# A change to a kernel

A Trainium2 kernel in raw Bass. Each change is traced through the code before it is run; then its result is given, and at the end why.

## The inputs

From the reference program:

~~~python
D_MODEL = 1024
BATCH = 1
SEQ = 256
DEPTH = 1
HEAD_DIM = 64
N_HEADS_FOX = 8
N_HEADS_DIL = 8
D_FOX = N_HEADS_FOX * HEAD_DIM
D_DIL = N_HEADS_DIL * HEAD_DIM
D_MIX = D_FOX + D_DIL
D_PROJ = 3 * D_FOX + 3 * D_DIL + N_HEADS_FOX
DIL_PATTERNS = ((128, 1), (512, 4), (2048, 16))
BLOCK = 128
ROPE_THETA = 10000.0
N_GROUPS = 4
EXPERTS_PER_GROUP = 8
N_EXPERTS = N_GROUPS * EXPERTS_PER_GROUP
TOP_K_INNER = 2
D_EXPERT = 512
EPS = 1e-6
NEG = -1e30
FORGET_BIAS_INIT = 3.0
DEPTH_2 = 2
GRID_W = 64
CTX_LEN = 256
N_DIFF_HEADS = 6
DIFF_HEAD_DIM = 64
DIFF_V_DIM = 2 * DIFF_HEAD_DIM
N_FOURIER_GROUPS = 4
FOURIER_GROUP_DIM = 64
ATTN_QK_W = N_DIFF_HEADS * 2 * DIFF_HEAD_DIM
ATTN_V_W = N_DIFF_HEADS * DIFF_V_DIM
FOURIER_W = N_FOURIER_GROUPS * FOURIER_GROUP_DIM
EVEN_IN_W = 2 * ATTN_QK_W + ATTN_V_W + FOURIER_W
EVEN_MIX_W = ATTN_V_W + FOURIER_W
CONV_K = 3
N_EXPERTS_2 = 16
EC_CAPACITY_FACTOR = 2
D_EXPERT_2 = 1024
ROPE_BASE = 10000.0
Q_BLOCK = 128
N_ODD = DEPTH_2 // 2
def setup_inputs(seed=0):
    out = dict(first_inputs(seed))
    for name, value in second_inputs(seed + 1).items():
        if name != "x":
            out[name + "_2"] = value
    return out
def setup_inputs(seed=0):
    import zlib
    import numpy as np
    out = dict(_drawn_inputs(seed))
    spreads = {}
    factors = {'q_norm_fox': 4.823,
     'k_norm_fox': 3.163,
     'q_norm_dil': 2.936,
     'k_norm_dil': 3.381,
     'out_norm_fox': 2.724,
     'out_norm_dil': 3.616,
     'b_router_group': 8.0,
     'b_router_expert': 4.656,
     'norm_mix_2': 5.848,
     'norm_ffn_2': 6.842,
     'attn_q_norm_2': 8.0,
     'attn_k_norm_2': 8.0,
     'lam_q1_2': 3.204,
     'lam_k1_2': 3.01,
     'lam_q2_2': 4.155,
     'lam_k2_2': 3.607,
     'attn_subln_2': 8.0}
    for name, (base, spread) in spreads.items():
        noise = np.random.default_rng([zlib.crc32(name.encode()), seed]).standard_normal(out[name].shape)
        drawn = base * np.exp(spread * noise) if base else spread * noise
        out[name] = __import__('jax').numpy.asarray(drawn.astype(out[name].dtype))
    for name, factor in factors.items():
        out[name] = (out[name] * factor).astype(out[name].dtype)
    return out
~~~

## The kernel

This version passes the check below. Parts that the changes do not touch are left out, as marked.

~~~python
from contextlib import ExitStack
import numpy as np
import concourse.bass as bass
from concourse import mybir
F32 = mybir.dt.float32
I32 = mybir.dt.int32
ALU = mybir.AluOpType
ACT = mybir.ActivationFunctionType
AX = mybir.AxisListType
P = 128
S = 256
T = S // P
D = 1024
KD = D // P
NC = 512
HD = 64
EPS = 1e-6
NEG = -1e30
SLOTS = 6
C = 32
E1, E2 = 32, 16
GE = 4
G1 = 4
PC = 7
ARENA = 12288
HEAD = 8192
UPPER = 4096
# ... lines 28 to 34 stand in the diff
class Mixture:
    def __init__(self, steps, ne, nf, nd, arrived, done, first, done0, k0, scale, shift, gate, fresh, stage):
        self.stage, self.lent = stage, LENT[stage]
        self.guests = GUESTS if stage == 1 else {}
# ... lines 39 to 45 left out
def rope_tables(ang, half):
    sign = np.where((np.arange(HD) // half) % 2 == 0, -1.0, 1.0)
    return np.cos(ang), np.sin(ang) * sign
def constants():
    p = np.arange(P)
    blocks = lambda a: a.reshape(T, P, -1).transpose(1, 0, 2).reshape(P, -1)
    q, k = np.arange(S)[:, None], np.arange(S)[None, :]
    d = q - k
    causal = np.where(d >= 0, 0.0, NEG)
    count = sum(((d >= 0) & (d % r == 0) & (d // r <= P)).astype(np.float64) for r in (1, 4, 16))
    dilated = np.where(count > 0, np.log(np.maximum(count, 1.0)), NEG)
    pos = np.arange(S, dtype=np.float32)
    inv = (1.0 / (np.float32(10000.0) ** (np.arange(0, HD, 2, dtype=np.float32) / np.float32(HD)))).astype(np.float32)
    a1 = pos[:, None] * inv[None, :]
    cos1, sin1 = rope_tables(np.concatenate([a1, a1], 1), HD // 2)
    nf = HD // 4
    inv2 = (np.float32(10000.0) ** (-np.arange(nf, dtype=np.float32) / np.float32(nf))).astype(np.float32)
    ar = np.floor(pos / HD).astype(np.float32)[:, None] * inv2
    ac = (pos % HD).astype(np.float32)[:, None] * inv2
    cos2, sin2 = rope_tables(np.concatenate([ar, ar, ac, ac], 1), nf)
    ws = 2 * np.pi * ((np.arange(S)[:, None] * np.arange(S)) % S) / S
    wd = 2 * np.pi * ((np.arange(HD)[:, None] * np.arange(HD)) % HD) / HD
    two = np.eye(2)
# ... lines 69 to 75 stand in the diff
        "chan": np.concatenate([np.kron(two, np.cos(wd)), np.kron(two, np.sin(wd))], 1),
        "dftc": blocks(np.cos(ws) / np.sqrt(S * HD)), "dfts": blocks(-np.sin(ws) / np.sqrt(S * HD)),
    }
    at, cols = {}, 0
    for name, a in parts.items():
        at[name] = (cols, a.shape[1])
        cols += a.shape[1]
    return at, np.concatenate([a.astype(np.float32) for a in parts.values()], 1)
CONST_AT, CONST = constants()
COLS = ["norm_mix", "norm_ffn", "out_norm", "norm_mix0", "norm_mix1", "norm_ffn0", "norm_ffn1", "subln", "c", "c_ctx",
        "b00", "b01", "b03", "b04", "b10", "b11", "b13", "b14", "conv0", "conv1", "conv2", "b_forget"]
ROWS = ["q_fox", "k_fox", "q_dil", "k_dil", "q_att", "k_att", "lam_q1", "lam_k1", "lam_q2", "lam_k2", "b_router"]
ROW_W = [HD] * 10 + [G1 + E1]
ROW_AT = dict(zip(ROWS, np.cumsum([0] + ROW_W[:-1]).tolist()))
# ... lines 90 to 99 left out
    items, at = [], {}
# ... lines 101 to 104 left out
        at[stage, n] = len(items)
# ... lines 106 to 112 left out
    after = [[], [(0, 0)], [], [(0, 1)], [(1, 0), (1, 1)], [(3, 0), (3, 1)]]
# ... lines 114 to 126 left out
    after = [[], [(2, 0)], [(2, 1), (4, 0)], [(4, 1)], [(5, 0), (5, 1)], [(6, 0), (6, 1), (7, 0), (7, 1)]]
# ... lines 128 to 135 left out
    after = [[(8, 0), (8, 1)], [(9, 0)], [(9, 1), (10, 0)], [(10, 1), (11, 0), (11, 1)], [], []]
# ... lines 137 to 146 left out
def transformer_blocks(nc, x, ctx_in, w_in, w_out, w_gate, w_up, w_down, ada_w, ada_b, attn_w_in, attn_w_out,
                       conv_w_in, conv_w_out, moe_w_gate, moe_w_up, moe_w_down, router, const_in, cols_in, rows_in, out):
    items, ITEM = plan_items()
    stack = ExitStack()
    with stack:
        def sb(name, shape, dt=F32):
            return stack.enter_context(nc.sbuf_tensor(name, shape, dt))
        def sem(name):
            return stack.enter_context(nc.semaphore(name))
        bank = [stack.enter_context(nc.psum_tensor(f"bank{i}", [P, NC], F32)) for i in range(8)]
        ring_all = sb("ring", [P, SLOTS, KD, NC])
        ring = [ring_all[:, i, :, :] for i in range(SLOTS)]
        n_const = CONST.shape[1]
        room = sb("room", [P, n_const + D + sum(ROW_W)])
        cb, ada_acc, rows = room[:, 0:n_const], room[:, n_const:n_const + D], room[:, n_const + D:]
        cols = sb("cols", [P, len(COLS), KD])
        router_sb = sb("router_sb", [P, KD, G1 + E1 + 2 * E2 + 8])
        low = sb("low", [P, 2 * T * D])
        xn = low[:, 0:T * D].rearrange("p (t d) -> p t d", d=D)
        hT = low[:, T * D:].rearrange("p (k s) -> p k s", s=S)
        h = sb("h", [P, T, D])
        gate_rows = sb("gate_rows", [P, 2, 2, D])
        gate_strips = sb("gate_strips", [P, QW])
# ... lines 170 to 178 stand in the diff
        arena_at = [0]
        def carve(*shape, at=None):
            n = int(np.prod(shape))
            if at is not None:
# ... lines 183 to 191 left out
        def const(name):
            a, n = CONST_AT[name]
            return cb[:, a:a + n]
        def row(name, n=HD):
            return rows[:, ROW_AT[name]:ROW_AT[name] + n]
        def col(name):
            return cols[:, COLS.index(name), :]
        ident = const("ident")
# ... lines 200 to 226 left out
        first_loaded, const_loaded, ctx_loaded, half_loaded = (sem(n + "_loaded") for n in ("first", "const", "ctx", "half"))
        rows_moved = [sem(f"rows_moved{t}") for t in range(T)]
        dve_chain, pool_chain = sem("dve_chain"), sem("pool_chain")
        chain_at = {"dve": 0}
        def dve_step(ins):
            chain_at["dve"] += 1
            ins.then_inc(dve_chain, 1)
            nc.vector.wait_ge(dve_chain, chain_at["dve"])
# ... lines 235 to 258 left out
        def norm_act(j, src, i, ready):
# ... lines 260 to 264 left out
            nc.scalar.activation(dst[:, 0, :], src[:, 0, :], ACT.Square, scale=float(D) ** -0.5, accum_out=ss[:, 0:1]).then_inc(sq_done[0], 1)
# ... lines 266 to 269 left out
        def norm_dve(j, src, i, ready):
# ... lines 271 to 275 left out
            nc.vector.tensor_tensor_reduce(out=dst[:, 1, :], in0=src[:, 1, :], in1=src[:, 1, :], scale=1.0 / D, scalar=EPS,
                                           op0=ALU.mult, op1=ALU.add, accum_out=ss[:, 1:2]).then_inc(sq_done[1], 1)
# ... lines 278 to 292 left out
        def keep_pe(n, b=0):
            for _ in range(n):
                nc.tensor.matmul(IDLE[b][:, 0:P], some, some, start=True, stop=True)
# ... lines 296 to 312 left out
        def tr_act(i, t, dst, scale, shift, banks=TR):
            nc.scalar.wait_ge(tr_done, 4 * i + 2 * t + 1)
            for k in range(4):
                bias = zero_col[:, 0:1] if shift is None else shift[:, k:k + 1]
# ... lines 317 to 319 left out
        def tr_dve(i, t, dst, scale, shift, banks=TR):
            nc.vector.wait_ge(tr_done, 4 * i + 2 * t + 2)
            for k in range(4, KD):
                bias = zero_col[:, 0:1] if shift is None else shift[:, k:k + 1]
# ... lines 324 to 378 left out
        def ada_use_dve(j, banks):
# ... lines 380 to 387 left out
            if sec == G_M:
# ... lines 389 to 391 left out
                dve.tensor_tensor(g[:, NC:D], g[:, NC:D], banks[1][:, :], ALU.add).then_inc(ada_used, 1)
# ... lines 393 to 404 left out
        def heads(name, units, sq, qn, tmp, first_ready, banks):
# ... lines 406 to 479 left out
            def gain_dve(u):
# ... lines 481 to 489 left out
                dve.tensor_tensor(view(qn[:, q % 2, 0:n]), view(banks[u % NB][:, 0:n]),
                                  r8.unsqueeze(2).broadcast_to([P, nh, HD]), ALU.mult).then_inc(qns, 1)
# ... lines 492 to 499 left out
                if un["rope"]:
                    dve.wait_ge(qgs, q + 1)
                    dve.tensor_tensor(view(qn[:, q % 2, 0:n]), view(sq[:, q % 2, 0:n]),
                                      un["rope"][0].unsqueeze(1).broadcast_to([P, nh, HD]), ALU.mult).then_inc(cosd, 1)
            def rot_pool(u):
# ... lines 505 to 508 left out
                _, sin, half = un["rope"]
# ... lines 510 to 601 left out
        sp_pr_pt = carve(6 * S)
# ... lines 603 to 636 left out
        def lambda_act():
            nc.scalar.wait_ge(lam_steps, 1)
            nc.scalar.activation(small[:, 12:14], small[:, 12:14], ACT.Exp).then_inc(lam_steps, 1)
# ... lines 640 to 653 left out
        def forget_sum_pe():
            nc.tensor.wait_ge(forget_steps, FG_COPIED)
            nc.tensor.matmul(FG, const("stack")[:, C - 8:C], fs, start=True, stop=True).then_inc(forget_steps, 1)
# ... lines 657 to 660 left out
        def forget_act():
            nc.scalar.wait_ge(forget_steps, FG_Z)
            nc.scalar.activation(fa[0:8, :], fa[0:8, :], ACT.Exp, scale=-1.0).then_inc(forget_steps, 1)
            nc.scalar.wait_ge(forget_steps, FG_EXP)
            nc.scalar.activation(fa[0:8, :], fa[0:8, :], ACT.Ln, bias=const("ones")[0:8, 0:1]).then_inc(forget_steps, 1)
# ... lines 666 to 686 left out
        def bias_dve(n):
            nc.vector.wait_ge(cb_mm, n + 1)
            for t in range(T):
                w = P * (t + 1)
                nc.vector.tensor_tensor((bias1 if t else bias0)[:, 2 * n:2 * n + 2, :],
                                        TR[n % 2][:, :].rearrange("p (h k) -> p h k", k=S)[:, :, 0:w],
                                        const(f"causal{t}").unsqueeze(1).broadcast_to([P, 2, w]), ALU.add).then_inc(cb_done, 1)
# ... lines 694 to 711 left out
        def max_dve(u):
# ... lines 713 to 720 left out
            bias = const(f"dilated{t}") if br else (bias1 if t else bias0)[:, hd, :]
            nc.vector.tensor_tensor_reduce(out=sp[:, u % 2, 0:w], in0=bank[2 + u % 2][:, 0:w], in1=bias, scale=-1.0, scalar=3e38,
                                           op0=ALU.add, op1=ALU.min, accum_out=negm[:, u:u + 1]).then_inc(at_m, 1)
        def exp_act(u):
# ... lines 725 to 729 left out
            nc.scalar.activation(pr[:, u % 2, 0:w], sp[:, u % 2, 0:w], ACT.Exp, bias=negm[:, u:u + 1], scale=-1.0,
                                 accum_out=lsum[:, u:u + 1]).then_inc(at_e, 1)
# ... lines 732 to 760 left out
        def out1_dve(g):
            dve = nc.vector
            t, br, _ = att1[8 * g]
            rl = small[:, 96:104]
            dve.wait_ge(at_v, 8 * (g + 1))
            dve.wait_ge(at_e, 8 * (g + 1))
            dve_step(nc.vector.reciprocal(rl, lsum[:, 8 * g:8 * g + 8]))
            nc.vector.tensor_tensor(h[:, t, br * NC:(br + 1) * NC].rearrange("p (h d) -> p h d", d=HD),
                                    bank[5][:, :].rearrange("p (h d) -> p h d", d=HD),
                                    rl.unsqueeze(2).broadcast_to([P, 8, HD]), ALU.mult).then_inc(at_o, 1)
        def out1_act(g):
            t, br, _ = att1[8 * g]
# ... lines 773 to 775 left out
            nc.scalar.activation(sq_junk[:, :], h[:, t, br * NC:(br + 1) * NC], ACT.Square,
                                 accum_out=small[:, 104 + g:105 + g]).then_inc(at_q, 1)
        out1_root = {}
        def out1_sum_dve(g):
            nc.vector.wait_ge(at_q, g + 1)
            sums_added(small[:, 104 + g:105 + g], NC)
            out1_root[g] = chain_at["sums"]
        def out1_norm_dve(g):
            t, br, _ = att1[8 * g]
            sl = h[:, t, br * NC:(br + 1) * NC]
            nc.vector.wait_ge(roots_done, out1_root[g])
            nc.vector.tensor_scalar(sl, sl, small[:, 108 + g:109 + g], float(NC) ** 0.5, ALU.mult, ALU.mult).then_inc(at_n, 1)
        def out1_pool(g):
# ... lines 789 to 805 stand in the diff
            return bank[4 if g == 3 and k >= 2 else 7][:, k * P:(k + 1) * P]
        def turn_out1_pe(g):
            pe = nc.tensor
            t, br, _ = att1[8 * g]
# ... lines 810 to 815 left out
            for k in range(4):
                last = nc.tensor.transpose(turned_out1(g, k), h[:, t, br * NC + k * P:br * NC + (k + 1) * P], ident)
            last.then_inc(on_tr, 1)
        def put_out1_act(g):
            t, br, _ = att1[8 * g]
            nc.scalar.wait_ge(on_tr, g + 1)
            for k in range(2 if g == 3 else 4):
                last = nc.scalar.activation(hT[:, 4 * br + k, t * P:(t + 1) * P], turned_out1(g, k), ACT.Identity,
                                            bias=zero_col[:, 0:1], scale=on_cols[:, 4 * br + k:4 * br + k + 1])
            last.then_inc(on_act, 1)
        def put_out1_dve(g):
            if g < 3:
                return
            t, br, _ = att1[8 * g]
# ... lines 830 to 895 left out
        def unit_gain_dve(n):
# ... lines 897 to 903 left out
            v.tensor_tensor(per_head(csq), per_head(ck[n]), row("k_att").unsqueeze(1).broadcast_to([P, 8, HD]), ALU.mult).then_inc(cu_gained, 1)
# ... lines 905 to 914 left out
        def ctx_load_act():
# ... lines 916 to 920 left out
            nc.scalar.dma_start(rows[:, c:c + 2 * HD], rows_in[:, c:c + 2 * HD].broadcast_to([P, 2 * HD])).then_inc(ctx_loaded, 16)
        def ctx_square_act():
            nc.scalar.wait_ge(ctx_loaded, 64)
            for t in range(T):
                nc.scalar.activation(ctx_junk, ctx_rows[t], ACT.Square, scale=float(D) ** -0.5, accum_out=ctx_ss[:, t:t + 1]).then_inc(ctx_sq, 1)
# ... lines 926 to 937 left out
        def ctx_turn_pe(t, e):
# ... lines 939 to 941 left out
            for b in range(2):
                for k in range(4 * b, 4 * b + 4):
                    last = nc.tensor.transpose(CT[b][:, (k % 4) * P:(k % 4 + 1) * P], ctx_rows[t][:, k::KD], ident)
                last.then_inc(ctx_tr, 1)
        def ctx_put_act(t):
# ... lines 947 to 949 left out
            for k in range(4):
                last = nc.scalar.activation(ctxT[:, k, t * P:(t + 1) * P], CT[0][:, k * P:(k + 1) * P], ACT.Identity,
                                            bias=mod_ctx[:, 0, k:k + 1], scale=mod_ctx[:, 1, k:k + 1])
# ... lines 953 to 964 left out
        def attend1(s):
# ... lines 966 to 970 left out
                yield "values", s - 3
            g, at = divmod(s - 10, 8)
            if g >= 0 and at < 3:
# ... lines 974 to 981 stand in the diff
            yield "proj", (0, 0, 4)
            yield "proj", (1, 0, 4)
            for u in range(6):
                yield "proj", (u, 4 if u < 2 else 0, KD)
                yield "sum", u
                if u:
                    yield "ada_add", 1
# ... lines 989 to 992 left out
                yield "ada_add", ADDS_EARLY[u] - (1 if u else 0)
                if u >= 2:
                    yield "tr", u - 2
            for u in range(6, 12):
# ... lines 997 to 1005 left out
                yield "ada_add", 2 if u < 8 else 1
                if u == 11:
                    yield "bias", 0
                    yield "bias", 1
                yield "proj", (u, 3, 6)
                yield from attend1(s + 1)
                yield "ada_add", 1 if u < 10 else 2
                if u > 6:
                    yield "tr", u - 1
                if u == 11:
                    yield "bias", 2
                    yield "bias", 3
# ... lines 1018 to 1020 left out
                yield "ada_add", 1
# ... lines 1022 to 1025 left out
            yield "out_norm", 3
            yield "turn_out", 3
            yield "out_mm", (0, 1, 0)
        def block1_pe():
# ... lines 1030 to 1039 stand in the diff
                elif what == "forget":
                    if i == 0:
                        forget_strips_pe()
                    elif i == 1:
# ... lines 1044 to 1053 left out
                elif what == "bias":
# ... lines 1055 to 1068 left out
        def load_gate_act(l):
            nc.scalar.dma_start(gate_rows[:, 1, 0, :], ada_b[l:l + 1, G_M * D:(G_M + 1) * D].broadcast_to([P, D])).then_inc(gate_loaded[l][0], 16)
        def load_strips_act(l):
            for j in range(4):
                at = G_F * D + j * QW
# ... lines 1074 to 1085 stand in the diff
                nc.scalar.activation(condT[:, :, c], col(name), ACT.Silu).then_inc(cond_done, 1)
            act.wait_ge(const_loaded, 48)
            lambda_act()
            for what, i in steps1():
# ... lines 1090 to 1103 left out
                    copy_act(i)
                elif what == "out":
                    out1_act(i)
                elif what == "turn_out":
# ... lines 1108 to 1114 stand in the diff
            for name in ("k_fox", "k_dil"):
                dve_step(nc.vector.tensor_scalar(row(name), row(name), float(HD) ** 0.5, None, ALU.mult))
            lambda_dve()
            w1 = router_sb[:, :, 0:G1 + E1]
            dve_step(nc.vector.tensor_tensor(w1, w1, col("norm_ffn").unsqueeze(2).broadcast_to([P, KD, G1 + E1]), ALU.mult))
            for what, i in steps1():
# ... lines 1121 to 1133 left out
                elif what == "ada_add":
# ... lines 1135 to 1137 left out
                elif what == "bias":
# ... lines 1139 to 1163 left out
        act_s = carve(KD, C)
        z_s = carve(QW)
        scaled = carve(T, GE * C)
        wselT = carve(2, S)
        assert arena_at[0] <= UPPER
        r_temps = [carve(T, E1, at=UPPER - 2 * S + n * T * E1) for n in range(6)]
        logits = carve(T, G1 + E1)
# ... lines 1171 to 1174 left out
        rankm, comb = (room[:, spare + n * T * E1:spare + (n + 1) * T * E1].rearrange("p (t e) -> p t e", e=E1) for n in range(2))
        assert spare + 2 * T * E1 <= n_const + D + ROW_AT["b_router"]
# ... lines 1177 to 1180 left out
        lg_mm, rt_act, rt_dve, rk_mm = sem("logits_mm"), sem("route_act"), sem("route_dve"), sem("rank_mm")
# ... lines 1182 to 1187 left out
        LG = [bank[1], bank[0]]
        shift_row = router_sb[:, 0, E2:2 * E2]
        def logits_pe(m, c0, n, banks):
            pe, i = nc.tensor, 2 * m + 1
# ... lines 1192 to 1199 stand in the diff
                    nc.tensor.matmul(LG[0][:, P:P + n], const("ones"), shift_row, start=True, stop=True)
                for k in range(KD):
                    last = nc.tensor.matmul(LG[t][:, 0:n], hT[:, k, t * P:(t + 1) * P], router_sb[:, k, c0:c0 + n],
                                            start=(k == 0), stop=(k == KD - 1))
                last.then_inc(lg_mm, 1)
# ... lines 1205 to 1212 stand in the diff
                nc.vector.wait_ge(norm_roots[t], 2 * m + 2)
                ins = nc.vector.scalar_tensor_tensor(logits[:, t, 0:n], LG[t][:, 0:n], rs[:, t:t + 1], extra, ALU.mult, ALU.add)
                dve_step(ins)
        def router_dve(l):
            v = nc.vector
            w = router_sb[:, :, G1 + E1 + l * E2:G1 + E1 + (l + 1) * E2]
            spent = router_sb[:, :, 0:E2]
            v.wait_ge(ada_used, job_at[6 * l + SC_F, 0] + 1)
            dve_step(v.tensor_tensor(spent, w, mod[:, l, 2, :].unsqueeze(2).broadcast_to([P, KD, E2]), ALU.mult))
            dve_step(v.tensor_reduce(shift_row, spent.rearrange("p k e -> p e k"), AX.X, ALU.add))
# ... lines 1223 to 1284 stand in the diff
            keep_pe(FILL[1])
        CAP = 2 * S // E2
        aff = r_temps[0][:, :, 0:E2]
        workT, maskT, slotT = (xgT[0:E2, 2 * n:2 * n + 2, :].rearrange("p a b -> p (a b)") for n in range(3))
# ... lines 1289 to 1332 stand in the diff
        y_closed = sem("y_closed")
        GU = [bank[0], bank[1]]
        SUMS, WT = bank[2], bank[3]
        XG = [bank[0], bank[1], bank[2], bank[3]]
# ... lines 1337 to 1354 left out
        for stage in (2, 3):
            at = ITEM["moe", stage - 1]
            for i in range(6 * E2):
# ... lines 1358 to 1394 left out
        def gather_act(M, k, g, r):
            for kk in range(0, KD, 2):
                nc.scalar.wait_ge(M.gathered, nth_group(M, KD * g + kk + 1, KD, r, k))
                bias = zero_col[:, 0:1] if M.shift is None else M.shift[:, kk:kk + 1]
                nc.scalar.activation(xgT[:, gathered_at(M, g) + kk, :], XG[kk % 4][:, 0:GE * C], ACT.Identity, bias=bias,
                                     scale=M.scale[:, kk:kk + 1]).then_inc(M.xg_act, 1)
        def gather_dve(M, k, g, r):
            v = nc.vector
            for kk in range(1, KD, 2):
                v.wait_ge(M.gathered, nth_group(M, KD * g + kk + 1, KD, r, k))
                bias = zero_col[:, 0:1] if M.shift is None else M.shift[:, kk:kk + 1]
                v.tensor_scalar(xgT[:, gathered_at(M, g) + kk, :], XG[kk % 4][:, 0:GE * C], M.scale[:, kk:kk + 1], bias,
                                ALU.mult, ALU.add).then_inc(M.xg_dve, 1)
        def select_dve(M, k, g, r, looped):
# ... lines 1409 to 1420 left out
            iota = const("iota").unsqueeze(1).unsqueeze(1).broadcast_to([P, T, GE, C])
            rank = rank.unsqueeze(3).broadcast_to([P, T, GE, C])
            v.tensor_tensor(four(scaled[:, :, :]), iota, rank, ALU.is_equal).then_inc(M.sel, 1)
            v.wait_ge(M.sel, nth_group(M, 2 * g + 1, 2, r, k))
            v.tensor_tensor(scaled[:, :, :], scaled[:, :, :], rs.unsqueeze(2).broadcast_to([P, T, GE * C]), ALU.mult).then_inc(M.sel, 1)
            v.tensor_tensor(four(wsel[:, b, :]), iota, rank, ALU.is_equal).then_inc(M.wsel, 1)
# ... lines 1427 to 1500 left out
        def down_pe(M, k, e, r):
# ... lines 1502 to 1506 left out
            for part in range(M.nd):
# ... lines 1508 to 1510 left out
                w = wait_moe_item(pe, M, i, r, k).rearrange("p (k n) -> p k n", n=D)
# ... lines 1512 to 1529 left out
        def back_pe(M, k, e, r):
# ... lines 1531 to 1533 left out
            for n, order in enumerate((((0, 0), (0, 2), (1, 1), (1, 3)), ((0, 1), (0, 3), (1, 0), (1, 2)))):
                if n:
                    pe.wait_ge(M.y, nth(M, 8 * e + 4, 8, r, k))
                for t, j in order:
                    rows_, at = slice(32 * j, 32 * j + 32), (j % 2) * QW
                    nc.tensor.matmul(Y[2 * t + j // 2][:, at:at + QW], wselT[rows_, e % 2, t * P:(t + 1) * P], z_s[rows_, :],
                                     start=(n == 0 and e == 0 and M.fresh), stop=(n == 1 and e == M.ne - 1 and M.gate is not None)).then_inc(M.y, 1)
# ... lines 1541 to 1574 left out
        def turn_act_dve(M, k, e, r):
            nc.vector.wait_ge(M.act, nth(M, e + 1, 1, r, k))
            nc.vector.transpose(act_s[:, 0:M.w // C, :].rearrange("p k c -> p (k c)"), silu_s[:, 0:M.w]).then_inc(M.a_turned, 1)
# ... lines 1578 to 1698 left out
        def pass_pool(M, k):
# ... lines 1700 to 1702 left out
            with pool.Fori(0, LOOPS) as r:
                for g in (2, 3):
# ... lines 1705 to 1708 left out
                    nc.gpsimd.tensor_copy(cm_g[:, b, :], comb[:, :, bass.ds(at, GE)]).then_inc(M.staged, 1)
        def load_expert(M, k, e, r, looped, src, free):
            def put(i, rows_):
# ... lines 1712 to 1714 left out
                if i in M.lent:
                    n = M.lent[i]
                    nc.sync.dma_start(lent[n].rearrange("p (k n) -> p k n", n=rows_.shape[2]), rows_).then_inc(lent_arrived[n], 16)
                    return
                slot = ring_place(M, i) % SLOTS
                nc.sync.dma_start(ring[slot][:, :, :].rearrange("p a b -> p (a b)").rearrange("p (k n) -> p k n", n=rows_.shape[2]),
                                  rows_).then_inc(M.arrived[slot], 16)
            def put_pair(i, rows_):
# ... lines 1723 to 1725 left out
                slots = ring_all[:, at % SLOTS:at % SLOTS + 2, :, :].rearrange("p s a b -> p (s a b)")
                nc.sync.dma_start(slots.rearrange("p (k n) -> p k n", n=rows_.shape[2]), rows_).then_inc(arrived[at % SLOTS], 16)
# ... lines 1728 to 1777 left out
        MX = Mixture(kind1, E1, 1, 1, [sem(f"more_arrived{i}") for i in range(SLOTS)], sem("more_item_done"), 0, 0, 1, col("norm_ffn"), None,
# ... lines 1779 to 1783 left out
        def more_passes(eng, passes, hint, one_pass, at_end=None):
            name = f"more_passes_{eng.engine.name}"
            eng.br_lt(passes, 1, on_true=name + "_none", on_false=name).branch_hint(hint)
            with nc.body(name, valid_engines=[eng.engine]):
                with eng.Fori(0, passes) as p:
                    one_pass(p)
                if at_end:
                    eng.wait_ge(MX.done, (passes * (MX.per * E1)))
# ... lines 1792 to 1794 left out
        def more_dve(p):
            nc.vector.tensor_scalar(rankm[:, :, :], rankm[:, :, :], -float(C), None, ALU.add).then_inc(shifted, 1)
# ... lines 1797 to 1928 left out
        def max2_dve(u):
            for m in range(2):
                w = 2 * u + m
                nc.vector.wait_ge(a2_s, w + 1)
                nc.vector.tensor_reduce(negm2[:, w:w + 1], bank[2 + m][:, :], AX.X, ALU.max, negate=True).then_inc(a2_m, 1)
        def exp2_act(u):
            for m in range(2):
# ... lines 1936 to 1939 left out
                nc.scalar.activation(pr2[w % 4], bank[2 + m][:, :], ACT.Exp, bias=negm2[:, w:w + 1],
                                     accum_out=lsum2[:, w:w + 1]).then_inc(a2_e, 1)
# ... lines 1942 to 1995 left out
        def out2_sum_dve(g):
            v = nc.vector
            _, nh = out2_rows(g)
# ... lines 1999 to 2009 left out
        def out2_norm_dve(g):
# ... lines 2011 to 2013 left out
            nc.vector.tensor_tensor(o, o, small[:, 216:216 + nh].unsqueeze(2).broadcast_to([P, nh, DV]), ALU.mult).then_inc(a2_o, 1)
# ... lines 2015 to 2338 left out
        def _(sp):
            for t in range(T):
                sp.dma_start(xn[:, t, :], x[0, t * P:(t + 1) * P, :]).then_inc(rows_moved[t], 16)
            sp.dma_start(cols[:, :, :], cols_in.rearrange("p (n k) -> p n k", k=KD)).then_inc(first_loaded, 16)
            sp.dma_start(ident, const_in[:, 0:P]).then_inc(first_loaded, 16)
            for half, landed in enumerate((half_loaded, arrived[0])):
                of = slice(4 * half, 4 * half + 4)
                first = w_in[0][:, items[0][1]:items[0][1] + NC].rearrange("(p k) n -> p k n", p=P)
                sp.dma_start(ring[0][:, of, :], first[:, of, :]).then_inc(landed, 16)
            sp.dma_start(router_sb[:, :, :], router.rearrange("(p k) n -> p k n", k=KD)).then_inc(const_loaded, 16)
            sp.dma_start(rows[:, :], rows_in.broadcast_to([P, sum(ROW_W)])).then_inc(const_loaded, 16)
# ... lines 2350 to 2362 left out
                sp.wait_ge(M2[1].y_added, 4 + 2 * (t + 1))
                sp.dma_start(out[0, t * P:(t + 1) * P, :], xn[:, t, :]).then_inc(rows_moved[t], 16)
            for t in range(T):
                sp.wait_ge(rows_moved[t], 32)
# ... lines 2367 to 2373 stand in the diff
            pass_pool(M1, 0)
            ctx_root_pool()
            for n in range(T):
# ... lines 2377 to 2383 left out
        def _(act):
# ... lines 2385 to 2402 left out
        def _(dve):
# ... lines 2404 to 2424 left out
        def _(pe):
# ... lines 2426 to 2478 left out
~~~

## The check

Each version is built for the chip and then run in the instruction-level simulator with its race detector on. The run must end, and the outputs must be finite and agree with the reference within bounds. A version can fail by a data race, a semaphore race, a deadlock, NaN or inf, wrong values, a read of memory that it has not written, or a refusal by the build. The simulator fills memory that was never written with NaN and refuses most reads of bytes that still belong to an earlier tile.

## Change 1, to the kernel above

~~~diff
--- before.py
+++ after.py
@@ -28,7 +28,7 @@
 QW = D // 4
 LENT = {0: {}, 1: {4: "room", 5: "arena", 6: "upper", 9: "gate_rows", 10: "low"},
         2: {4: "arena", 5: "upper", 6: "room", 9: "gate_rows", 10: "low"}, 3: {4: "upper", 5: "arena", 6: "room", 9: "gate_rows", 10: "low"}}
-FILL = (20, 5, 5, 25, 9, 22, 12, 7, 4, 9, 4)
+FILL = (8, 5, 5, 25, 25, 22, 12, 7, 4, 9)
 CTX_LOAD, CTX_TURN, UNITS, UNIT_TURN = 20, {21: 0, 22: 1}, {24: 0, 28: 1}, {25: 0, 26: 1}
 PAIRED = (4, 14)
 LAM_INIT = 0.8 - 0.6
@@ -69,7 +69,7 @@
     parts = {
         "ident": np.eye(P), "before": p[:, None] < p[None, :], "ones": np.ones((P, P)),
         "stack": p[:, None] % C == np.arange(C)[None, :],
-        "iota": np.repeat(np.arange(C)[None, :], P, 0),
+        "iota": np.repeat(1 + np.arange(C)[None, :], P, 0),
         "causal0": causal[:P, :P], "causal1": causal[P:, :],
         "dilated0": dilated[:P, :P], "dilated1": dilated[P:, :],
         "cos1": blocks(cos1), "sin1": blocks(sin1), "cos2": blocks(cos2), "sin2": blocks(sin2),
@@ -170,9 +170,8 @@
         mod = sb("mod", [P, 2, 4, KD])
         mod_ctx = sb("mod_ctx", [P, 2, KD])
         condT = sb("condT", [P, KD, 2])
-        columns = sb("columns", [P, 9 + KD + 1 + 1])
+        columns = sb("columns", [P, 9 + KD + 1])
         zero_col, minus_half, on_cols = columns[:, 0:1], columns[:, 1:9], columns[:, 9:10 + KD]
-        one_cell = columns[0:1, 10 + KD:11 + KD]
         small = sb("small", [P, 224])
         flag = sb("flag", [P, 1], I32)
         arena = sb("arena", [P, ARENA])
@@ -789,17 +788,20 @@
             root_pool(small[:, 108 + g:109 + g], small[:, 104 + g:105 + g])
         on_tr, on_act, on_dve = sem("on_tr"), sem("on_act"), sem("on_dve")
         on_steps = sem("on_loaded_and_turned")
-        on_row = sp_pr_pt[0:1, 0:D + P]
+        on_rows = sp_pr_pt[0:KD + 1, 0:P]
         sub_col = on_cols[:, KD:KD + 1]
+        def gain_rows_load_act():
+            a = COLS.index("out_norm") * KD
+            nc.scalar.dma_start(on_rows[0:KD, :].rearrange("k (q a) -> k q a", a=KD),
+                                cols_in[:, a:a + KD].rearrange("(k q) a -> k q a", k=KD)).then_inc(on_steps, 16)
+            a = COLS.index("subln") * KD
+            nc.scalar.dma_start(on_rows[KD:KD + 1, :].rearrange("k (q a) -> k q a", a=KD),
+                                cols_in[0:P // KD, a:a + KD].unsqueeze(0)).then_inc(on_steps, 16)
         def gain_cols_pe():
-            nc.tensor.wait_ge(on_steps, 16)
-            for k in range(KD + 1):
-                if k == KD:
-                    nc.tensor.wait_ge(first_loaded, 48)
-                last = nc.tensor.matmul(bank[3][:, k:k + 1], on_row[:, k * P:(k + 1) * P], one_cell, start=True, stop=True)
-            last.then_inc(on_steps, 1)
+            nc.tensor.wait_ge(on_steps, 32)
+            nc.tensor.matmul(bank[3][:, 0:KD + 1], on_rows, ident[0:KD + 1, 0:KD + 1], start=True, stop=True).then_inc(on_steps, 1)
         def gain_cols_dve():
-            nc.vector.wait_ge(on_steps, 17)
+            nc.vector.wait_ge(on_steps, 33)
             dve_step(nc.vector.tensor_copy(on_cols[:, :], bank[3][:, 0:KD + 1]))
             nc.vector.tensor_scalar(sub_col, sub_col, (1.0 - LAM_INIT) * float(2 * HD) ** 0.5, None, ALU.mult)
         def turned_out1(g, k):
@@ -974,8 +976,9 @@
                 yield ("out", "out_sum", "out_norm")[at], g
             for step in AFTER1.get(s, ()):
                 yield step
-            if 18 <= s < 24:
-                yield "ada_add", 1
+            if s in ADDS_LATE:
+                yield "ada_add", ADDS_LATE[s]
+        ADDS_LATE = {18: 1, 19: 3, 20: 2}
         ADDS_EARLY = (1, 2, 2, 2, 3, 2)
         def steps1():
             yield "strips", 0
@@ -1030,10 +1033,10 @@
             pe = nc.tensor
             pe.wait_ge(setup_done, 1)
             keep_pe(FILL[4])
-            gain_cols_pe()
-            keep_pe(FILL[10])
+            pe.wait_ge(first_loaded, 32)
             tr_pe(0, 0, xn_ready(0, 0), AB)
             tr_pe(0, 1, xn_ready(0, 1), own=True)
+            gain_cols_pe()
             for what, i in steps1():
                 if what == "proj":
                     h1["proj_pe"](*i)
@@ -1074,12 +1077,9 @@
                 nc.scalar.dma_start(gate_strips[32 * j:32 * j + 32, :], ada_b[l:l + 1, at:at + QW].broadcast_to([C, QW])).then_inc(gate_loaded[l][1], 16)
         def block1_act():
             act = nc.scalar
-            a = COLS.index("out_norm") * KD
-            act.dma_start(on_row[:, 0:D].rearrange("o (p k) -> o p k", k=KD), cols_in[:, a:a + KD].unsqueeze(0)).then_inc(on_steps, 16)
-            a = COLS.index("subln") * KD
-            act.dma_start(on_row[:, D:D + P].rearrange("o (p k) -> o p k", k=KD), cols_in[0:P // KD, a:a + KD].unsqueeze(0)).then_inc(first_loaded, 16)
+            gain_rows_load_act()
             norm_act(0, xn, 0, [(rows_moved[0], 16)])
-            act.wait_ge(first_loaded, 48)
+            act.wait_ge(first_loaded, 32)
             tr_act(0, 0, hT, col("norm_mix"), None, AB)
             tr_act(0, 1, hT, col("norm_mix"), None)
             for c, name in enumerate(("c", "c_ctx")):
@@ -1108,7 +1108,7 @@
                     put_out1_act(i)
         def block1_dve():
             norm_dve(0, xn, 0, [(rows_moved[1], 16)])
-            nc.vector.wait_ge(first_loaded, 48)
+            nc.vector.wait_ge(first_loaded, 32)
             tr_dve(0, 0, hT, col("norm_mix"), None, AB)
             tr_dve(0, 1, hT, col("norm_mix"), None)
             nc.vector.wait_ge(const_loaded, 48)
@@ -1192,8 +1192,7 @@
             for t in range(T):
                 if t:
                     tr_pe(i, t, out_ready(m, t), banks)
-                    if m == 1:
-                        keep_pe(FILL[7])
+                    keep_pe(FILL[7])
                 for s_, v in hT_ready(i, t):
                     pe.wait_ge(s_, v)
                 if m and t == 0:
@@ -1205,8 +1204,8 @@
         def logits_act(i, banks):
             for t in range(T):
                 raw_act(i, t, banks)
-        def logits_dve(m, n, extra):
-            for t in range(T):
+        def logits_dve(m, n, extra, only=None):
+            for t in range(T) if only is None else (only,):
                 nc.vector.wait_ge(lg_mm, 2 * m + t + 1)
                 if m and t == 0:
                     dve_step(nc.vector.tensor_copy(extra, LG[0][:, P:P + n]))
@@ -1223,62 +1222,64 @@
             dve_step(v.tensor_tensor(w, w, mod[:, l, 3, :].unsqueeze(2).broadcast_to([P, KD, E2]), ALU.mult))
         def bc(a, *shape):
             return a.broadcast_to([P, *shape])
-        def first_max_dve(z, iota, n, best, eq, idx):
+        TAKEN, UNLIKE = 1e30, 2e30
+        eq_g, pen_g, zg = r_temps[0][:, :, 0:G1], r_temps[0][:, :, G1:2 * G1], r_temps[0][:, :, 2 * G1:3 * G1]
+        first8, pair8 = r_temps[4][:, :, 0:8], r_temps[4][:, :, 8:16]
+        zrest, zexp, zsel, taken = r_temps[1], r_temps[2], r_temps[3], r_temps[5]
+        gmax, gidx, gsum, nbest, esum, gtop = (small[:, 120 + 2 * n:122 + 2 * n] for n in range(6))
+        def route1_tile_dve(t):
             v = nc.vector
-            dve_step(v.tensor_reduce(best, z, AX.X, ALU.max))
-            dve_step(v.tensor_tensor(eq, z, bc(best.unsqueeze(2), T, n), ALU.is_equal))
-            dve_step(v.scalar_tensor_tensor(eq, eq, -64.0, bc(iota.unsqueeze(1), T, n), ALU.mult, ALU.add))
-            dve_step(v.tensor_reduce(idx, eq, AX.X, ALU.min))
-            dve_step(v.tensor_tensor(eq, eq, bc(idx.unsqueeze(2), T, n), ALU.is_equal))
-        one_g, one_a, one_b = r_temps[0][:, :, 0:G1], r_temps[1], r_temps[2]
-        zsel, zg, taken = r_temps[3], r_temps[4][:, :, 0:G1], r_temps[5][:, :, :]
-        gmax, gidx, gsum, best1, best2, eidx, ediff, gtop = (small[:, 120 + 2 * n:122 + 2 * n] for n in range(8))
-        gpen = r_temps[4][:, :, 8:8 + G1]
+            z, of = logits[:, t, 0:G1], slice(t, t + 1)
+            logits_dve(0, G1 + E1, row("b_router", G1 + E1), t)
+            v.tensor_reduce(gmax[:, of], z, AX.X, ALU.max, negate=True).then_inc(rt_dve, 1)
+            v.wait_ge(rt_dve, 3 * t + 1)
+            dve_step(v.tensor_scalar(eq_g[:, t, :], z, gmax[:, of], 0.0, ALU.add, ALU.is_equal))
+            dve_step(v.scalar_tensor_tensor(eq_g[:, t, :], eq_g[:, t, :], -64.0, const("iota")[:, 0:G1], ALU.mult, ALU.add))
+            dve_step(v.tensor_reduce(gidx[:, of], eq_g[:, t, :], AX.X, ALU.min))
+            dve_step(v.tensor_scalar(pen_g[:, t, :], eq_g[:, t, :], gidx[:, of], NEG, ALU.not_equal, ALU.mult))
+            dve_step(v.tensor_tensor(zsel[:, t, :].rearrange("p (g e) -> p g e", g=G1), logits[:, t, G1:].rearrange("p (g e) -> p g e", g=G1),
+                                     pen_g[:, t, :].unsqueeze(2).broadcast_to([P, G1, E1 // G1]), ALU.add))
+            dve_step(v.max(first8[:, t, :], zsel[:, t, :]))
+            v.tensor_scalar(nbest[:, of], first8[:, t, 0:1], -1.0, None, ALU.mult).then_inc(rt_dve, 1)
+            dve_step(v.tensor_copy(pair8[:, t, 0:2], first8[:, t, 0:2]))
+            dve_step(v.match_replace(zrest[:, t, :], pair8[:, t, :], zsel[:, t, :], TAKEN))
+            v.tensor_scalar(taken[:, t, :], zrest[:, t, :], TAKEN, None, ALU.is_equal).then_inc(rt_dve, 1)
         def route1_dve():
             v = nc.vector
-            logits_dve(0, G1 + E1, row("b_router", G1 + E1))
-            iota = const("iota")
-            first_max_dve(logits[:, :, 0:G1], iota[:, 0:G1], G1, gmax, one_g, gidx)
-            v.tensor_tensor(zg, logits[:, :, 0:G1], bc(gmax.unsqueeze(2), T, G1), ALU.subtract).then_inc(rt_dve, 1)
-            dve_step(v.tensor_scalar(gpen, one_g, -NEG, NEG, ALU.mult, ALU.add))
-            dve_step(v.tensor_tensor(zsel[:, :, :].rearrange("p t (g e) -> p t g e", g=G1),
-                                     logits[:, :, G1:].rearrange("p t (g e) -> p t g e", g=G1),
-                                     gpen.unsqueeze(3).broadcast_to([P, T, G1, E1 // G1]), ALU.add))
-            first_max_dve(zsel[:, :, :], iota, E1, best1, one_a[:, :, :], eidx)
-            dve_step(v.scalar_tensor_tensor(zsel[:, :, :], one_a[:, :, :], 2 * NEG, zsel[:, :, :], ALU.mult, ALU.add))
-            first_max_dve(zsel[:, :, :], iota, E1, best2, one_b[:, :, :], eidx)
-            v.tensor_tensor(taken, one_a[:, :, :], one_b[:, :, :], ALU.add).then_inc(rt_dve, 1)
-            v.tensor_tensor(ediff, best2, best1, ALU.subtract).then_inc(rt_dve, 1)
-            v.wait_ge(rt_act, 2)
-            dve_step(v.tensor_reduce(gsum, zg, AX.X, ALU.add))
-            dve_step(v.scalar_tensor_tensor(gsum, ediff, 1.0, gsum, ALU.add, ALU.mult))
-            dve_step(v.reciprocal(gtop, gsum))
-            dve_step(v.tensor_tensor(ediff, ediff, gtop, ALU.mult))
-            dve_step(v.tensor_tensor(comb[:, :, :], one_a[:, :, :], bc(gtop.unsqueeze(2), T, E1), ALU.mult))
-            dve_step(v.tensor_tensor(zsel[:, :, :], one_b[:, :, :], bc(ediff.unsqueeze(2), T, E1), ALU.mult))
-            dve_step(v.tensor_tensor(comb[:, :, :], comb[:, :, :], zsel[:, :, :], ALU.add))
+            dve_step(v.memset(pair8, UNLIKE))
+            for t in range(T):
+                route1_tile_dve(t)
+            v.wait_ge(rt_dve, 6)
+            v.wait_ge(rt_act, 4)
+            dve_step(v.tensor_tensor(comb[:, :, :], taken[:, :, :], zexp[:, :, :], ALU.mult))
+            dve_step(v.tensor_reduce(esum, comb[:, :, :], AX.X, ALU.add))
+            dve_step(v.tensor_tensor(esum, esum, gsum, ALU.mult))
+            dve_step(v.reciprocal(gtop, esum))
+            dve_step(v.tensor_tensor(comb[:, :, :], comb[:, :, :], bc(gtop.unsqueeze(2), T, E1), ALU.mult))
             v.wait_ge(rk_mm, 1)
-            dve_step(v.tensor_tensor(zsel[:, :, :], bank[1][:, 0:T * E1].rearrange("p (t e) -> p t e", t=T), taken, ALU.mult))
-            dve_step(v.scalar_tensor_tensor(rankm[:, :, :], zsel[:, :, :], -1.0, taken, ALU.add, ALU.add))
             v.tensor_reduce(small[:, 140:141], bank[1][:, T * E1:(T + 1) * E1], AX.X, ALU.max).then_inc(rt_dve, 1)
+            dve_step(v.scalar_tensor_tensor(rankm[:, :, :], bank[1][:, 0:T * E1].rearrange("p (t e) -> p t e", t=T), 1.0, taken[:, :, :],
+                                            ALU.add, ALU.mult))
         def flag_dve():
             v = nc.vector
             iota = const("iota")
-            v.wait_ge(rt_dve, 4)
-            dve_step(v.tensor_scalar(small[:, 144:144 + PC], iota[:, 1:1 + PC], float(C), small[:, 140:141], ALU.mult, ALU.is_lt))
+            v.wait_ge(rt_dve, 7)
+            dve_step(v.tensor_scalar(small[:, 144:144 + PC], iota[:, 0:PC], float(C), small[:, 140:141], ALU.mult, ALU.is_lt))
             dve_step(v.tensor_reduce(small[:, 141:142], small[:, 144:144 + PC], AX.X, ALU.add))
             v.tensor_copy(flag[:, :], small[:, 141:142]).then_inc(flag_done, 1)
         def route1_act():
-            nc.scalar.wait_ge(rt_dve, 1)
-            nc.scalar.activation(zg, zg, ACT.Exp).then_inc(rt_act, 1)
-            nc.scalar.wait_ge(rt_dve, 3)
-            nc.scalar.activation(ediff, ediff, ACT.Exp).then_inc(rt_act, 1)
+            for t in range(T):
+                nc.scalar.wait_ge(rt_dve, 3 * t + 1)
+                nc.scalar.activation(zg[:, t, :], logits[:, t, 0:G1], ACT.Exp, bias=gmax[:, t:t + 1], accum_out=gsum[:, t:t + 1]).then_inc(rt_act, 1)
+                nc.scalar.wait_ge(rt_dve, 3 * t + 2)
+                nc.scalar.activation(zexp[:, t, :], zsel[:, t, :], ACT.Exp, bias=nbest[:, t:t + 1]).then_inc(rt_act, 1)
         def rank_pe():
-            keep_pe(FILL[0])
-            nc.tensor.wait_ge(rt_dve, 2)
             R = bank[1]
+            nc.tensor.wait_ge(rt_dve, 3)
             nc.tensor.matmul(R[:, 0:E1], const("before"), taken[:, 0, :], start=True, stop=True)
             nc.tensor.matmul(R[:, E1:2 * E1], const("ones"), taken[:, 0, :], start=True, stop=False)
+            keep_pe(FILL[0])
+            nc.tensor.wait_ge(rt_dve, 6)
             nc.tensor.matmul(R[:, E1:2 * E1], const("before"), taken[:, 1, :], start=False, stop=True)
             nc.tensor.matmul(R[:, 2 * E1:3 * E1], const("ones"), taken[:, 0, :], start=True, stop=False)
             nc.tensor.matmul(R[:, 2 * E1:3 * E1], const("ones"), taken[:, 1, :], start=False, stop=True).then_inc(rk_mm, 1)
@@ -1289,44 +1290,49 @@
         best8 = xgT[0:E2, 6, 0:8]
         onesT = xgT[0:E2, 8:10, :].rearrange("p a b -> p (a b)")
         aff_steps = sem("aff_steps")
-        AF_Z, AF_EXP, AF_COMB, AF_TURNED, AF_SLOT, AF_BACK = range(1, 7)
+        AF_Z, AF_EXP, AF_COMB, AF_TURNED, AF_MASK, _, AF_BOTH, AF_BACK = range(1, 9)
         def route2_dve(l):
             v = nc.vector
             logits_dve(1 + l, E2, router_sb[:, 1, E2:2 * E2])
             z = logits[:, :, 0:E2]
             dve_step(v.tensor_reduce(gmax, z, AX.X, ALU.max))
             v.tensor_tensor(aff, z, bc(gmax.unsqueeze(2), T, E2), ALU.subtract).then_inc(aff_steps, 1)
-            v.wait_ge(aff_steps, 6 * l + AF_EXP)
+            v.wait_ge(aff_steps, 8 * l + AF_EXP)
             dve_step(v.tensor_reduce(gsum, aff, AX.X, ALU.add))
             dve_step(v.reciprocal(gtop, gsum))
             v.tensor_tensor(comb[:, :, 0:E2], aff, bc(gtop.unsqueeze(2), T, E2), ALU.mult).then_inc(aff_steps, 1)
             dve_step(v.memset(onesT, 1.0))
-            v.wait_ge(aff_steps, 6 * l + AF_TURNED)
+            v.wait_ge(aff_steps, 8 * l + AF_TURNED)
             left = bank[1][0:E2, 0:S]
             for n in range(CAP // 8):
                 dve_step(v.max(best8, left))
                 dve_step(v.match_replace(workT, best8, left, -1.0))
                 left = workT
-            dve_step(v.tensor_scalar(maskT, workT, 0.0, None, ALU.is_lt))
-            dve_step(v.tensor_tensor_scan(slotT, onesT, maskT, 0.0, ALU.mult, ALU.add))
-            v.tensor_tensor(slotT, slotT, maskT, ALU.mult).then_inc(aff_steps, 1)
-            v.wait_ge(aff_steps, 6 * l + AF_BACK)
-            dve_step(v.tensor_scalar(rankm[:, :, 0:E2], bank[2][:, 0:T * E2].rearrange("p (t e) -> p t e", t=T), -1.0, None, ALU.add))
+            v.tensor_scalar(maskT, workT, 0.0, None, ALU.is_lt).then_inc(aff_steps, 1)
+            v.wait_ge(aff_steps, 8 * l + AF_MASK)
+            v.tensor_tensor_scan(slotT, onesT, maskT, 0.0, ALU.mult, ALU.add).then_inc(aff_steps, 1)
+            slots, chosen = (bank[2][:, n * T * E2:(n + 1) * T * E2].rearrange("p (t e) -> p t e", t=T) for n in range(2))
+            v.wait_ge(aff_steps, 8 * l + AF_BOTH)
+            dve_step(v.tensor_copy(rankm[:, :, 0:E2], chosen))
+            v.wait_ge(aff_steps, 8 * l + AF_BACK)
+            dve_step(v.tensor_tensor(rankm[:, :, 0:E2], slots, rankm[:, :, 0:E2], ALU.mult))
         def route2_act(l):
-            nc.scalar.wait_ge(aff_steps, 6 * l + AF_Z)
+            nc.scalar.wait_ge(aff_steps, 8 * l + AF_Z)
             nc.scalar.activation(aff, aff, ACT.Exp).then_inc(aff_steps, 1)
         def route2_pe(l):
             pe = nc.tensor
             keep_pe(FILL[2], 1)
-            pe.wait_ge(aff_steps, 6 * l + AF_COMB)
+            pe.wait_ge(aff_steps, 8 * l + AF_COMB)
             for t in range(T):
                 last = nc.tensor.transpose(bank[1][0:E2, t * P:(t + 1) * P], comb[:, t, 0:E2], ident)
             last.then_inc(aff_steps, 1)
             keep_pe(FILL[3], 1)
-            pe.wait_ge(aff_steps, 6 * l + AF_SLOT)
-            for t in range(T):
-                last = nc.tensor.transpose(bank[2][:, t * E2:(t + 1) * E2], slotT[:, t * P:(t + 1) * P], ident[0:E2, 0:E2])
-            last.then_inc(aff_steps, 1)
+            for n, (rows_, step) in enumerate(((maskT, AF_MASK), (slotT, AF_BOTH))):
+                pe.wait_ge(aff_steps, 8 * l + step)
+                for t in range(T):
+                    at = ((1 - n) * T + t) * E2
+                    last = nc.tensor.transpose(bank[2][:, at:at + E2], rows_[:, t * P:(t + 1) * P], ident[0:E2, 0:E2])
+                last.then_inc(aff_steps, 1)
         STEPS = ("sel", "wsel", "staged", "gathered", "xg_act", "xg_dve", "g_act", "u_dve", "turned", "silu", "act",
                  "a_turned", "z", "w_turned", "wT", "y", "y_added")
         kind1, kind2 = ([sem(f"{kind}_{n}") for n in STEPS] for kind in ("m1", "m2"))
@@ -2367,7 +2373,6 @@
         @block.gpsimd
         def _(pool):
             nc.gpsimd.memset(zero_col[:, :], 0.0)
-            nc.gpsimd.memset(one_cell, 1.0)
             nc.gpsimd.memset(minus_half[:, :], -0.5).then_inc(setup_done, 1)
             block1_pool()
             norm_pool(1)
~~~

### Trace

1. The hunks, in diff order.
- `FILL` loses its eleventh entry; indices 0 and 4 change (8, 25).
- `"iota"` holds 1..32 instead of 0..31.
- `columns` shrinks by one and `one_cell` goes.
- Gain columns: nine rows `on_rows` on partitions 0 to 8, two DMAs on `on_steps`, one matmul into `bank[3]`.
- `ADDS_LATE` reshapes the late `ada_add` steps.
- `block1_pe`: `first_loaded` wait, `gain_cols_pe` after the transposes. The ACT and DVE waits fall from 48 to 32.
- `logits_pe`: `keep_pe(FILL[7])` for every m. `logits_dve` gains `only`.
- Routing 1: rewritten per tile, with `rt_dve`, `rt_act`, `r_temps` and `small[:,120:132]`; `rank_pe` is split around a fill.
- Routing 2: `aff_steps` takes 8 values per layer; mask and slot rows are both transposed into `bank[2]`.
- Pool loses one memset.

2. Constants. `FILL` has ten entries, indices 0 to 9; the printed use of `FILL[10]` is removed. `columns` has 9+8+1 = 18 columns, and `on_cols` is 9:18, which fits. `minus_half`'s memset still carries `setup_done`. Closed on the printed lines.

3. Gain rows. Before, channel n sat at `on_row[0, n]`. Now row k, column 8q+a comes from `cols_in` row 16k+q, hence channel 128k+8q+a. For k=0 this is 0..127, for k=3 it is 384..511, for k=7 it is 896..1023. Row 8 takes `subln` from 16 rows of 8, which is 128 values. All 9×128 elements are written before use: two DMAs give 16 each, and `wait_ge(on_steps, 32)` needs both in full. The matmul has K=9, M=128, N=9, `on_rows.T @ I`, so `bank[3][c,k]` is row k, element c. `ident` is covered by `pe.wait_ge(first_loaded, 32)` earlier on the PE queue, since only the `cols` and `ident` DMAs now increment that semaphore. The PE adds 1, and DVE waits 33. Closed. Which banks `AB` holds, and where `gain_cols_dve` is called, are left out, so reuse of `bank[3]` cannot be judged.

4. `ada_add`. Old count: s = 18..23, one each, 6. New: 1+3+2 = 6. The dictionary is bound before the generator body that reads it is run. PE, ACT, DVE and Pool walk the same `steps1`. Closed for the count; the ring timing lies in left-out lines.

5. Group choice, tile t. `gmax` is the negated maximum. `z + gmax == 0` marks the maximum; times -64 plus iota 1..4 gives -63..-60 for marked entries and 1..4 otherwise. The minimum is the first marked entry, and `not_equal` times NEG gives 0 there and -1e30 elsewhere. A base of 1 changes nothing here. `v.wait_ge(rt_dve, 3*t+1)` covers the reduction: value 1 for t=0, 4 for t=1. Closed.

6. Top two. Only one group of 8 experts stays finite-sized. `v.max` gives 8 sorted values; `pair8` holds the first two and six copies of 2e30, written by the memset. `match_replace` turns those two into 1e30 and `taken` tests for 1e30; the masked entries are about -1e30, so none is mistaken. ACT computes `exp(zsel - best)`: 1 and exp(second-best), masked ones 0. `comb` becomes taken·zexp/(esum·gsum), the old formula. ACT adds 2 per tile, `wait_ge(rt_act, 4)`. Could ACT read `nbest` early? It waits 3t+2, which is `nbest`'s own increment, and `zsel` was behind a `dve_step`. Closed.

7. Rank. PE waits `rt_dve` 3, which is tile 0's `taken`. It then writes `bank[1]`, which is `LG[0]`. Is tile 0's logits read finished? It was a `dve_step` before that increment. Tile 1's logits are in `bank[0]`. The group at columns E1:2E1 stays open over `keep_pe(FILL[0])`. Would its `start=True` clear the bits? Only if `IDLE[0]` were `bank[1]`. Its definition is left out, but the earlier version ran the same fill directly after the logits with DVE still to read `bank[1]` columns 0:36, and that would have overwritten them. The later waits are 6, `rk_mm` 1, and `flag_dve` on 7 = 3+3+1. Consistent.

8. Slots and iota. A taken token has rank+1, an untaken one 0; iota starts at 1, so 0 never matches. `more_dve` subtracts 32: untaken gives -32, rank+1 = 33 gives 1. Flags use `iota[:,0:PC]` = 1..7, the old values. For routing 2 the inclusive scan gives 1.. for chosen tokens, times the mask, now without the -1. Values agree.

9. Routing 2 counts, l=0. DVE 1, ACT 2, DVE 3, PE 4, DVE 5 (mask). Then DVE's scan adds one and PE's mask transposes add one, in either order. Is a wait met by differing increments? The value 6 is never waited on; 7 needs both. After 7 only the slot transposes add, giving 8. For l=1 the base is 8. There is no ambiguous wait and no cycle.

10. Memory after the value 7. On PE, `at = ((1 - n) * T + t) * E2`. For n=0 the mask goes to columns 32 and 48. For n=1 the slots go to columns 0 and 16, all in `bank[2]` on 128 partitions. PE passes `pe.wait_ge(aff_steps, 8 * l + step)` with step 7 and writes columns 0:32. DVE passes `v.wait_ge(aff_steps, 8 * l + AF_BOTH)`, also 7, and runs `v.tensor_copy(rankm[:, :, 0:E2], chosen)`, reading `bank[2]` columns 32:64. Does anything order these two? The slot transposes give 8, and DVE waits for 8 only after the copy. PE waits on nothing from the copy. So both are released by the same value, one to write and one to read.

11. Do disjoint columns save it? The Trainium skill's PSUM page says they do not: a TensorE write and a VectorE read of one bank and quadrant at once raise `PSUM_COLLISION`, also at disjoint columns, and semaphores must guard by bank × quadrant. All four quadrants are shared here. The old code had DVE read `bank[2]` only after the last transpose. Elsewhere the kernel keeps engines on separate banks, such as `bank[4 if g == 3 and k >= 2 else 7]`. This suspicion stays open as a fault.

12. Remaining: `keep_pe(FILL[7])` for m=0 and 2 rests on the unseen `IDLE[0]`. The last multiply reads `slots` after 8, and the copy itself is behind a `dve_step`. Nothing further.

13. Weighing. Values, counts and operands of the rewritten routing hold. The one fault found is the unordered pair in `bank[2]`, a PE slot transpose against the DVE copy of `chosen`, released by one semaphore value in each of the two layers. The forecast is a PSUM bank conflict reported as a data race; the doubt is whether the detector counts disjoint columns.

Verdict before the run: it fails with a data race (chance of passing: 27 in 100).

### Result

The version failed with a data race.

~~~text
PsumBankConflict: PSUM bank conflict (core 0): PE WRITE(bank2) and the earlier DVE READ(bank2) both use PSUM bank 2, partitions 0-31, and nothing orders them: the earlier instruction is DVE instruction #693 and engine PE is only synchronized with DVE instructions through #692.
Prior Instruction I-5270 : DVE TensorCopy wait:S[aff_steps]>=7 out=[dt.float32@room_set+4544:[[4708, 128], [32, 2], [1, 16]]] in=[dt.float32@bank2_set+32:[[512, 128], [1, 32]]]  update:S[dve_chain]++1
Current Instruction I-11341 :  PE Matmult wait:S[aff_steps]>=7 out=[dt.float32@bank2_set:[[512, 128], [1, 16]]] in=[dt.float32@room_set:[[4708, 16], [1, 16]], dt.float32@arena_set+512:[[12288, 16], [1, 128]]] start_tensor_calc=True stop_tensor_calc=True is_transpose=True tile_size=(32, 128) tile_position=(0, 0) 
~~~

## Trying a fix

Steps 10 and 11 found this fault: the DVE TensorCopy I-5270 of `chosen` and the PE Matmult I-11341, a slot transpose, share bank2 and both wait for `aff_steps` 7. The mask rows can take `bank[1]`, whose affinities are spent before `AF_MASK`, leaving `bank[2]` to the slots.

~~~diff
--- before.py
+++ after.py
@@ -1312,5 +1312,5 @@
             v.wait_ge(aff_steps, 8 * l + AF_MASK)
             v.tensor_tensor_scan(slotT, onesT, maskT, 0.0, ALU.mult, ALU.add).then_inc(aff_steps, 1)
-            slots, chosen = (bank[2][:, n * T * E2:(n + 1) * T * E2].rearrange("p (t e) -> p t e", t=T) for n in range(2))
+            slots, chosen = (bank[2 - n][:, 0:T * E2].rearrange("p (t e) -> p t e", t=T) for n in range(2))
             v.wait_ge(aff_steps, 8 * l + AF_BOTH)
             dve_step(v.tensor_copy(rankm[:, :, 0:E2], chosen))
@@ -1331,6 +1331,5 @@
                 pe.wait_ge(aff_steps, 8 * l + step)
                 for t in range(T):
-                    at = ((1 - n) * T + t) * E2
-                    last = nc.tensor.transpose(bank[2][:, at:at + E2], rows_[:, t * P:(t + 1) * P], ident[0:E2, 0:E2])
+                    last = nc.tensor.transpose(bank[1 + n][:, t * E2:(t + 1) * E2], rows_[:, t * P:(t + 1) * P], ident[0:E2, 0:E2])
                 last.then_inc(aff_steps, 1)
         STEPS = ("sel", "wsel", "staged", "gathered", "xg_act", "xg_dve", "g_act", "u_dve", "turned", "silu", "act",
~~~

The copy now reads `bank[1]` while slot transposes write `bank[2]`, so the pair shares no bank. DVE's reads of `left` in `bank[1]` end before the mask's increment to 5, for which PE waits. Counts and space stay the same. Later gathers into `bank[1]` likely follow `M.sel`, behind the final `dve_step`. What remains is a second fault later in the run, in layer 1 or the changed ranks, that this one hid. Chance of passing: 85 in 100.

The patched version passed the check.

The run confirms that moving the mask transposes to `bank[1]` ends the conflict and that no second fault shows; the patched version was not run on a chip. The patch cures the fault and keeps the overlap of copy and slot transposes. The forecast's words on later gathers rest on left-out waits. Reading `chosen` only after `AF_BACK` would also mend it, but gives up that overlap.

## Why change 1 failed

The rule is the one on the Trainium skill's PSUM page: accesses by two engines must be ordered per bank and quadrant, not per address. Before the change DVE read `bank[2]` only after `AF_BACK`, which followed the last slot transpose. A chip would be exposed too, since the page measured wrong reads for such overlap. No chip run of this kernel is shown.

The trace in hindsight. The forecast before the run was right, by the true cause. Steps 10 and 11 decided it, and they hold. The result settles the doubt left in step 13: the checker does count disjoint columns of one bank. Steps 7 and 12 rested on the left-out definition of `IDLE`, and step 7 also guessed the call order around `rank_pe`. Step 3 left the reuse of `bank[3]` open and step 4 the ring timing. The failing run alone does not settle all of these. The patched version keeps all those lines unchanged, so its run shows no conflict there in the simulator.

To carry over. When a handoff through one PSUM bank is split into two stages so that a read of the first part can overlap a matmul or transpose writing the second, check that the read is ordered against that write by bank and quadrant, even where the columns are disjoint.
